# A change to a kernel

A Trainium2 kernel in raw Bass. Each change is traced through the code before it is run; then its result is given, and at the end why.

## The inputs

From the reference program:

~~~python
D_MODEL = 1024
BATCH = 1
SEQ = 512
DEPTH = 2
CTX_LEN = 256
GRID_W = 64
N_BRANCH = 4
BRANCH_WIDTH = 256
RET_HEADS = 4
RET_DK = 64
RET_DV = 64
RET_CHUNK = 128
RET_THETA = 10000.0
GLA_HEADS = 4
GLA_DK = 64
GLA_DV = 64
GLA_RANK = 16
GLA_TAU = 16.0
GLA_CHUNK = 64
GQA_HEADS = 4
GQA_KV_HEADS = 2
GQA_DH = 64
DIFF_HEADS = 4
DIFF_DQK = 32
DIFF_DV = 64
Q_BLOCK = 128
ROPE_THETA = 10000.0
D_FF = 2816
CONV_W = 3
RMS_EPS = 1e-6
IN_WIDTH = sum(w for _, w in IN_SPLITS)
kernel_name = 'hybrid_parallel_ret_gla_gqa_diff_convffn'
_drawn_inputs = setup_inputs
def setup_inputs(seed: int = 0) -> dict:
    key = jax.random.key(seed)
    ks = iter(jax.random.split(key, 32))
    def nrm(shape, s):
        return jax.random.normal(next(ks), shape, jnp.float32) * s
    L = DEPTH
    ret_logit = jnp.log(2.0 ** (5.0 + jnp.arange(RET_HEADS, dtype=jnp.float32)) - 1.0)
    return {
        'x': nrm((BATCH, SEQ, D_MODEL), 1.0),
        'c': nrm((BATCH, D_MODEL), 1.0),
        'ctx': nrm((BATCH, CTX_LEN, D_MODEL), 1.0),
        'c_ctx': nrm((D_MODEL,), 1.0),
        'w_mod': nrm((L, D_MODEL, 6 * D_MODEL), 0.5 * D_MODEL ** -0.5),
        'b_mod': nrm((L, 6 * D_MODEL), 0.02),
        'norm1': 1.0 + nrm((L, D_MODEL), 0.02),
        'norm2': 1.0 + nrm((L, D_MODEL), 0.02),
        'w_in': nrm((L, D_MODEL, IN_WIDTH), D_MODEL ** -0.5),
        'ret_decay': ret_logit[None, None, :] + nrm((L, 2, RET_HEADS), 0.1),
        'gla_gate_up': nrm((L, 2, GLA_RANK, GLA_HEADS * GLA_DK), GLA_RANK ** -0.5),
        'gla_gate_b': nrm((L, 2, GLA_HEADS * GLA_DK), 0.1),
        'gla_norm': 1.0 + nrm((L, GLA_DV), 0.02),
        'gqa_qnorm': 1.0 + nrm((L, GQA_DH), 0.02),
        'gqa_knorm': 1.0 + nrm((L, GQA_DH), 0.02),
        'dif_qnorm': 1.0 + nrm((L, DIFF_DQK), 0.02),
        'dif_knorm': 1.0 + nrm((L, DIFF_DQK), 0.02),
        'dif_lambda': nrm((L, 4, DIFF_DQK), 0.1),
        'dif_subln': 1.0 + nrm((L, DIFF_DV), 0.02),
        'w_branch': nrm((L, N_BRANCH, BRANCH_WIDTH, D_MODEL), BRANCH_WIDTH ** -0.5),
        'w_out': nrm((L, D_MODEL, D_MODEL), D_MODEL ** -0.5),
        'w_up': nrm((L, D_MODEL, 2 * D_FF), D_MODEL ** -0.5),
        'conv_w': nrm((L, CONV_W, D_FF), CONV_W ** -0.5),
        'conv_b': nrm((L, D_FF), 0.02),
        'w_down': nrm((L, D_FF, D_MODEL), D_FF ** -0.5),
    }
def setup_inputs(seed=0):
    import zlib
    import numpy as np
    out = dict(_drawn_inputs(seed))
    spreads = {}
    factors = {'norm1': 6.057,
     'norm2': 6.457,
     'gla_gate_b': 7.786,
     'gla_norm': 8.0,
     'gqa_qnorm': 8.0,
     'gqa_knorm': 8.0,
     'dif_qnorm': 8.0,
     'dif_knorm': 8.0,
     'dif_lambda': 8.0,
     'dif_subln': 8.0,
     'conv_b': 8.0}
    for name, (base, spread) in spreads.items():
        noise = np.random.default_rng([zlib.crc32(name.encode()), seed]).standard_normal(out[name].shape)
        drawn = base * np.exp(spread * noise) if base else spread * noise
        out[name] = jnp.asarray(drawn.astype(out[name].dtype))
    for name, factor in factors.items():
        out[name] = (out[name] * factor).astype(out[name].dtype)
    return out
~~~

## The kernel

This version passes the check below. Parts that the changes do not touch are left out, as marked.

~~~python
import math
from contextlib import ExitStack
import numpy as np
import concourse.bass as bass
import concourse.mybir as mybir
from concourse.alu_op_type import AluOpType as ALU
F32 = mybir.dt.float32
U8 = mybir.dt.uint8
ACT = mybir.ActivationFunctionType
AX = mybir.AxisListType.X
P = 128
D = 1024
KT = D // P
LAT, CTX = 512, 256
T = LAT + CTX
TL, TC = LAT // P, CTX // P
NT = TL + TC
DEPTH = 2
GRID_W = 64
DFF = 2816
FT = DFF // P
MODT = 6 * D // P
RANK = 16
# ... lines 24 to 29 stand in the diff
    "gla": dict(n=1, feat=[1024, 1152, 1280, 1408, 2048], nq=2, tok=[1536, 1664, 1792, 1920]),
    "gqa": dict(n=2, feat=[2080, 2208, 2336], nq=2, tok=[2464]),
    "dif": dict(n=3, feat=[2592, 2720, 2848, 2976], nq=2, tok=[3104, 3232]),
}
VA_BMOD, VA_N1, VA_N2, VA_CB, VA_ROWS = 0, MODT, MODT + KT, MODT + 2 * KT, MODT + 2 * KT + FT
VB_CW, VB_C, VB_QN, VB_ROWS = 0, 3 * FT, 3 * FT + 2 * KT, 3 * FT + 2 * KT + 4
SMALL = [("ident", P), ("ones", P), ("sum64", P), ("sum32", P), ("perm64", P), ("perm32", P),
         ("tri", 2 * P), ("rest", 2 * P), ("two", P), ("swap", P)]
def constants():
# ... lines 39 to 45 left out
    for d in (64, 32):
        c[f"sum{d}"] = (j // d == i // d).astype(f) / d
        half = d // 2
        first = i % d < half
# ... lines 50 to 53 left out
    def rot(ang, dim):
        cs, sn = np.cos(ang).astype(f).T, np.sin(ang).astype(f).T
# ... lines 56 to 58 left out
    ret = rot(np.arange(LAT, dtype=f)[:, None] * freqs, 64)
    def axial(dim):
        ax = dim // 2
        fr = f(10000.0) ** (-np.arange(0, ax, 2, dtype=f) / f(ax))
        tok = np.arange(LAT)
# ... lines 64 to 78 left out
class Tally:
    def __init__(self):
        self.count, self.at = {}, {}
    def add(self, sem, key, by=1):
        self.count[sem] = self.count.get(sem, 0) + by
        self.at[key] = (sem, self.count[sem], 0)
    def loop(self, keys, iters, by=1):
        per = {}
        for sem, key in keys:
            per[sem] = per.get(sem, 0) + by
        seen = {}
        for sem, key in keys:
            seen[sem] = seen.get(sem, 0) + by
            self.at[key] = (sem, self.count.get(sem, 0) + seen[sem], per[sem])
        for sem, n in per.items():
            self.count[sem] = self.count.get(sem, 0) + n * iters
class Chain:
    def __init__(self, eng, sem):
        self.eng, self.sem, self.n, self.it = eng, sem, 0, None
    def __call__(self, ins):
        ins.then_inc(self.sem, 1)
# ... lines 100 to 102 left out
        else:
            self.eng.wait_ge(self.sem, self.it[0] * self.it[1] + self.n)
    def enter(self, i, per):
        self.it, self.start = (i, per), self.n
    def leave(self, iters):
        i, per = self.it
        assert self.n - self.start == per, (self.n - self.start, per)
        self.n, self.it = self.start + per * iters, None
# ... lines 111 to 117 stand in the diff
        nch[0] += len(keys) * iters
    def take(key, p, ready=None, iters=1, per=0):
        fill[key] = (p, fills[p], per, ready)
        fills[p] += 1
        if ready is None:
            ev.add(f"full{p}", ("full", key))
    for l in range(depth):
        nq = NT if l < depth - 1 else TL
        if l == 0:
            for k in range(KT):
# ... lines 128 to 145 stand in the diff
                            ev.add("strip_exps", ("ste", l, h))
                    if b != "gla":
                        for n in range(len(BR[b]["feat"])):
                            if b != "ret":
                                ev.add("squares", ("qksq", l, b, n))
                                take(("qkn", l, b, n), 2)
                                ev.add("turnable", ("turnable", l, b, n))
                            take(("rope", l, b, n), 3)
# ... lines 154 to 175 left out
                    for t in range(nq):
# ... lines 177 to 188 left out
                        if b != "gla":
                            take(("o", l, b, t), 3, ("pv", l, b, t, 3))
                    if b != "gqa":
                        ev.add("o_squares", ("osq", l, b))
                        ev.add("o_roots", ("oroot", l, b))
                        if b in ("ret", "gla"):
                            ev.add("o_silu", ("osilu", l, b))
# ... lines 196 to 201 stand in the diff
                for u in range(4):
                    for b in range(4):
                        take(("g", l, u, b), b % 2, "chunk")
                    for b in range(4):
                        fill[("yb", l, u, b)] = (2 + b % 2, fills[2 + b % 2], 0, "chunk" if b == 3 else None)
                        fills[2 + b % 2] += 1
                close(fill, fills, base, 2, [k for k in fill if k[0] in ("g", "yb") and k[1] == l])
# ... lines 209 to 212 left out
                for u in range(4):
                    take(("out", l, u), u % 2, "chunk")
                close(fill, fills, base, 2, [("out", l, u) for u in range(4)])
            for k in range(KT):
                ev.add("squares", ("sq", l, which, k))
                ev.add("squares_used", ("squ", l, which, k))
            take(("norm", l, which), 2, ("squ", l, which, KT - 1))
# ... lines 220 to 226 stand in the diff
        close(fill, fills, base, FT // 2, [("up", l, u) for u in range(4)])
        ev.loop([("conv_centre", ("cc", l, u)) for u in range(2)], FT // 2)
        ev.loop([("conv_silu", ("cs", l, u)) for u in range(2)], FT // 2)
        chunks([("down", l, u, j) for u in range(4) for j in range(3)], 2)
        base = list(fills)
        for u in range(4):
            take(("down", l, u), u % 2, "chunk")
        close(fill, fills, base, 2, [("down", l, u) for u in range(4)])
    for t in range(TL):
# ... lines 236 to 241 stand in the diff
        p, n, _, ready = fill[key]
        fill[key] = (p, n, per[p], ready)
    for p in range(4):
        fills[p] = base[p] + per[p] * iters
def bass_hybrid_backbone(nc, A, out):
    ev, chunk, fill, _ = schedule()
    ctx = ExitStack()
    with ctx:
        def sb(name, shape, dt=F32):
            return ctx.enter_context(nc.sbuf_tensor(name, shape, dt))
# ... lines 252 to 259 left out
        vec = sb("vec", [P, 2 * DEPTH, P])
# ... lines 261 to 266 left out
        modv = sb("modv", [P, MODT, 2])
        arena = sb("arena", [P, 24192])
        used = [0]
        def part(n):
# ... lines 271 to 284 left out
        pair = [ctx.enter_context(nc.psum_tensor(f"pair{i}", [P, 1024], F32)) for i in range(4)]
        S = {}
        for name in (["consts", "x_in", "out_done", "chunk_done", "dve", "act", "setup"]
# ... lines 288 to 290 left out
            S[name] = ctx.enter_context(nc.semaphore(name))
        def at(key, i=0):
            sem, n, per = ev.at[key]
            return S[sem], n + per * i if per else n
        def sem(key):
            return S[ev.at[key][0]]
        def chunk_no(key, i=0):
            n, per = chunk[key]
            return n, (n + per * i if per else n)
        def slot(key):
            return ring[:, chunk[key][0] % RING]
        def landed(key, i=0):
            n, per = chunk[key]
            return S[f"landed{n % RING}"], 16 * (n // RING + 1) + (16 * (per // RING) * i if per else 0)
        def room(key, i=0):
            p, n, per, _ = fill[key]
            assert n > 0
            return S[f"freed{p}"], n + per * i if per else n
        def filled(key, i=0, ck=None):
            ready = fill[key][3]
            if ready is None:
                return at(("full", key), i)
            if ready == "chunk":
                return S["chunk_done"], chunk_no(ck or key, i)[1] + 1
            return at(ready, i)
        def emptied(key, i=0):
            p, n, per, _ = fill[key]
            return S[f"freed{p}"], n + 1 + (per * i if per else 0)
        def psum(key):
            return pair[fill[key][0]]
        def freed(key):
            return S[f"freed{fill[key][0]}"]
# ... lines 323 to 333 left out
        cs = tiny[:, 40:56].rearrange("p (s k) -> p s k", s=2)
        a1 = tiny[:, 64:96].rearrange("p (w k s) -> p w k s", w=2, k=KT)
# ... lines 336 to 342 left out
        last = DEPTH - 1
# ... lines 344 to 359 left out
        NEAR, FAR = 7 * P, 5 * P
        _, strip, pt_r = cut(6 * 256 + 2 * T, 4 * (NEAR + FAR), 2 * T)
# ... lines 362 to 364 left out
        _, prob, pt_s = cut(6 * 256 + 2 * T, 4 * T, 2 * T)
        prob = prob.rearrange("p (b m t) -> p b m t", b=2, m=2)
        pt_s = pt_s.rearrange("p (b t) -> p b t", b=2)
        G = {}
        _, bT, el, work = cut(6 * 256, 4 * T, 4 * NT, 9 * 512)
# ... lines 370 to 408 left out
        def _(sp):
            def load(key, src, i=None, k=KT, w=P, ahead=0):
                n, now = chunk_no(key, 0 if i is None else i)
                if n >= RING or i is not None:
                    if ahead >= 0:
                        sp.wait_ge(S["chunk_done"], now - RING + 1 + ahead)
                sp.dma_start(slot(key)[:, 0:k, 0:w], src).then_inc(S[f"landed{n % RING}"], 16)
            sp.dma_start(xin[:, 0:TL], A["x"].rearrange("b (t p) d -> p (b t) d", p=P)).then_inc(S["x_in"], 16)
            sp.dma_start(xin[:, TL:NT], A["ctx"].rearrange("b (t p) d -> p (b t) d", p=P)).then_inc(S["x_in"], 16)
            for l in range(DEPTH):
                wm = A["w_mod"][l].rearrange("(k p) (c n) -> c p k n", p=P, n=P)
# ... lines 420 to 435 stand in the diff
                    for u in range(4):
                        for b in range(4):
                            load(("g", l, u, b), wg[bass.ds(4 * i + u + KT * b, 1)].squeeze(0), i, ahead=b // 3)
                        load(("g", l, u, 4), wb[bass.ds(4 * i + u, 1)].squeeze(0), i, ahead=-1)
                wo = A["w_out"][l].rearrange("(k p) (c n) -> c p k n", p=P, n=P)
                with sp.Fori(0, 2) as i:
# ... lines 442 to 450 stand in the diff
                        for j in range(3):
                            k = min(8, FT - 8 * j)
                            load(("down", l, u, j), wd[bass.ds(4 * i + u, 1), :, 8 * j:8 * j + k].squeeze(0), i, k=k)
            sp.wait_ge(S["out_done"], 16 * TL)
        @block.tensor
        def _(pe):
            pe.wait_ge(S["consts"], 16 * N_CONST)
            def projection(key, rhs, width, i=0, M=P, kt=KT):
                pe.wait_ge(*room(key, i))
                acc = psum(key)
                pe.wait_ge(*landed(key, i))
                for a, b in segs(width):
                    for k in range(kt):
                        mm = pe.matmul(acc[0:M, a:b], slot(key)[:, k, 0:M], rhs[:, k, a:b], start=k == 0, stop=k == kt - 1)
                mm.then_inc(S["chunk_done"], 1)
            def token_projection(key, tiles):
                pe.wait_ge(*room(key))
                acc = psum(key)
                pe.wait_ge(*landed(key))
                for t in range(tiles):
# ... lines 471 to 476 stand in the diff
                acc = psum(("norm", l, which))
                for k in range(KT):
                    pe.wait_ge(*at(("sq", l, which, k)))
                    for a, b in segs(W[l] if which == 2 else T):
                        mm = pe.matmul(acc[:, a:b], K["ones"], sqb[:, k % 2, a:b], start=k == 0, stop=k == KT - 1)
                    mm.then_inc(sem(("squ", l, which, k)), 1)
            def prep_tiles(l, b):
                dim = 32 if b == "dif" else 64
                for n in range(len(BR[b]["feat"])):
                    w = W[l] if is_q(b, n) else T
                    if b != "ret":
                        pe.wait_ge(*room(("qkn", l, b, n)))
# ... lines 489 to 493 left out
                    pe.wait_ge(*room(("rope", l, b, n)))
# ... lines 495 to 501 left out
            def retention(l):
                b = "ret"
                def scores(t, h):
                    pe.wait_ge(*room(("s", l, b, t, h)))
# ... lines 506 to 520 left out
            def values(l, b, t, h, weights):
                pt = weights[:, h % 2].rearrange("p (m n) -> p m n", n=P)
                if h == 0:
                    pe.wait_ge(*room(("o", l, b, t)))
                acc = psum(("o", l, b, t))
                pe.wait_ge(*emptied(("s", l, b, t, h) if b == "ret" else ("pt", l, b, t, h)))
# ... lines 527 to 532 left out
            def softmax(l, b):
                maps = 2 if b == "dif" else 1
                def scores(t, h):
                    for m in range(maps):
                        pe.wait_ge(*room(("s", l, b, t, h, m)))
# ... lines 538 to 547 left out
                pe.wait_ge(*at(("turned", l, b, len(BR[b]["feat"]) - 1)))
                if b == "gqa":
                    pe.wait_ge(*room(("swap", l)))
# ... lines 551 to 558 left out
                for n, (t, h) in enumerate(order):
# ... lines 560 to 563 left out
                    pe.wait_ge(*room(("pt", l, b, t, h)))
                    acc = psum(("pt", l, b, t, h))
                    if b == "dif":
                        pe.wait_ge(*at(("dif", l, b, t, h)))
# ... lines 568 to 573 left out
            def gla(l):
                pe.wait_ge(*emptied(("f", l, "gla", 4)))
                pe.wait_ge(*emptied(("t", l, "gla", 1)))
                for t in range(NT):
                    ts = slice(t * P, (t + 1) * P)
                    pe.wait_ge(*room(("logit", l, t)))
# ... lines 580 to 582 left out
                    pe.wait_ge(*room(("ktok", l, t)))
# ... lines 584 to 587 left out
                    pe.wait_ge(*room(("cum", l, t)))
# ... lines 589 to 596 left out
                    pe.wait_ge(*room(("rest", l, t)))
# ... lines 598 to 602 left out
                    pe.wait_ge(*room(("U", l, t)))
# ... lines 604 to 610 left out
                for t in range(NQ[l]):
                    ts = slice(t * P, (t + 1) * P)
                    pe.wait_ge(*room(("diag", l, t)))
# ... lines 614 to 620 left out
                    for n in range(len(LEVELS)):
                        pe.wait_ge(*room(("lev", l, t, n)))
# ... lines 623 to 632 left out
                    pe.wait_ge(*room(("o", l, "gla", t)))
# ... lines 634 to 642 left out
                    mm.then_inc(fullsem(("o", l, "gla", t)), 1)
            def turn_outputs(l, b):
# ... lines 645 to 648 left out
                for c in range(2):
                    pe.wait_ge(*room(("y", l, b, c)))
# ... lines 651 to 655 left out
            for k in range(KT):
                if k >= 4:
                    pe.wait_ge(*room(("x", k)))
                acc = psum(("x", k))
                for t in range(NT):
                    mm = pe.transpose(acc[:, t * P:(t + 1) * P], xin[:, t, k * P:(k + 1) * P], ident)
                mm.then_inc(fullsem(("x", k)), 1)
            for i in range(2 * DEPTH):
                pe.wait_ge(*room(("vec", i)))
                acc = psum(("vec", i))
                nr = VA_ROWS if i % 2 == 0 else VB_ROWS
# ... lines 667 to 688 stand in the diff
                        prep_tiles(l, b)
                        pe.wait_ge(*emptied(("t", l, b, len(BR[b]["tok"]) - 1)))
                        pe.wait_ge(*emptied(("t", l, b, max(0, len(BR[b]["tok"]) - 2))))
                        if b == "ret":
                            retention(l)
                        else:
                            softmax(l, b)
# ... lines 696 to 701 stand in the diff
                            projection(("g", l, u, b), hT, W[l], i)
                        pe.wait_ge(*landed(("g", l, u, 4), i))
                        for b in range(4):
                            pe.wait_ge(*room(("yb", l, u, b), i))
                            acc = psum(("yb", l, u, b))
                            for x, y in segs(W[l]):
                                for k in range(2):
                                    mm = pe.matmul(acc[:, x:y], slot(("g", l, u, 4))[:, 2 * b + k], yT[:, 2 * b + k, x:y],
                                                   start=k == 0, stop=k == 1)
                            mm.then_inc(fullsem(("yb", l, u, b)) if b < 3 else S["chunk_done"], 1)
                pe.wait_ge(*at(("merged", l, 3), 1))
                with pe.Fori(0, 2) as i:
                    for u in range(4):
                        projection(("out", l, u), mT, W[l], i)
                norm(l, 2)
                pe.wait_ge(*at(("h", l, 2, KT - 1)))
# ... lines 718 to 723 stand in the diff
                        pe.wait_ge(*room(("down", l, u), i))
                        acc = psum(("down", l, u))
                        for j in range(3):
                            key = ("down", l, u, j)
                            pe.wait_ge(*landed(key, i))
                            for x, y in segs(W[l]):
                                for k in range(min(8, FT - 8 * j)):
                                    mm = pe.matmul(acc[:, x:y], slot(key)[:, k], ff[:, 8 * j + k, x:y],
                                                   start=j == 0 and k == 0, stop=8 * j + k == FT - 1)
                            mm.then_inc(S["chunk_done"], 1)
            pe.wait_ge(*emptied(("down", last, 3), 1))
            for t in range(TL):
                pe.wait_ge(*room(("final", t)))
# ... lines 737 to 741 left out
        def _(act):
            link = Chain(act, S["act"])
# ... lines 744 to 748 left out
            for k in range(KT):
                act.wait_ge(*filled(("x", k)))
                acc = psum(("x", k))
                act.activation(xT[:, k], acc[:, 0:T], ACT.Copy).then_inc(freed(("x", k)), 1)
            act.wait_ge(*emptied(("vec", 1)))
            act.activation(tiny[:, 40:56], vec[:, 1, VB_C:VB_C + 2 * KT], ACT.Silu).then_inc(S["set0"], 1)
            act.wait_ge(S["set1"], 1)
            link(act.activation(pp1, pp1, ACT.Exp))
            act.activation(lamt, lamt, ACT.Exp).then_inc(S["set2"], 1)
            act.activation(pp1, pp1, ACT.Ln, bias=1.0).then_inc(S["set3"], 1)
            def norm(l, which):
                w = W[l] if which == 2 else T
# ... lines 761 to 767 stand in the diff
                        ins = act.activation(hT[:, k, x:y], tb[:, k % 2, x:y], ACT.Identity,
                                             scale=a1[:, which - 1, k, s:s + 1],
                                             bias=modv[:, 24 * (which - 1) + k, s:s + 1])
                    ins.then_inc(sem(("h", l, which, k)), 1)
            def out_of_psum(dst, key, w, scale=1.0):
                act.wait_ge(*filled(key))
                acc = psum(key)
                act.activation(dst, acc[0:dst.shape[0], 0:w], ACT.Copy, scale=scale).then_inc(freed(key), 1)
            def softmax(l, b):
# ... lines 777 to 779 left out
                def transposed(n):
# ... lines 781 to 784 left out
                    act.wait_ge(*filled(("pt", l, b, t, h)))
                    acc = psum(("pt", l, b, t, h))
                    act.activation(pt_s[:, h % 2, lo:T], acc[:, lo:T], ACT.Copy).then_inc(freed(("pt", l, b, t, h)), 1)
                for n, (t, h) in enumerate(order):
                    lo = 0 if t < TL else LAT
                    if n >= 2:
                        act.wait_ge(*filled(("pt", l, b, *order[n - 2])))
                    for m in range(maps):
# ... lines 793 to 795 left out
                        act.activation(prob[:, h % 2, m, lo:T], pair[fill[key][0]][:, lo:T], ACT.Exp, scale=scale,
                                       bias=nmx[:, c:c + 1],
                                       accum_out=rsum[t % 2][:, 4 * m + h:4 * m + h + 1]).then_inc(freed(key), 1)
# ... lines 799 to 802 left out
            def gla(l):
                for t in range(NT):
# ... lines 805 to 808 left out
                    act.wait_ge(*filled(("cum", l, t)))
# ... lines 810 to 813 left out
                    act.activation(el[:, 2:4, t:t + 1], cum[:, 2:4, 0:1], ACT.Exp).then_inc(freed(("cum", l, t)), 1)
                    act.wait_ge(*filled(("rest", l, t)))
                    acc = psum(("rest", l, t))
                    act.activation(G["ex"], acc[:, 0:512], ACT.Exp).then_inc(freed(("rest", l, t)), 1)
# ... lines 818 to 825 left out
            for l in range(DEPTH):
                norm(l, 1)
                for b in ("ret", "gla", "gqa", "dif"):
                    for n, c in enumerate(BR[b]["feat"]):
                        w = W[l] if is_q(b, n) else T
                        M = 32 if c == 2048 else P
                        act.wait_ge(*filled(("f", l, b, n)))
                        acc = psum(("f", l, b, n))
                        act.activation(q[0:M, n, 0:w], acc[0:M, 0:w], ACT.Copy,
                                       scale=0.125 if b == "gla" and is_q(b, n) else 1.0).then_inc(freed(("f", l, b, n)), 1)
                    for n in range(len(BR[b]["tok"])):
                        nt = NQ[l] if n >= 2 else NT
                        act.wait_ge(*filled(("t", l, b, n)))
# ... lines 839 to 850 left out
                    if b in ("gqa", "dif"):
                        for n in range(len(BR[b]["feat"])):
                            w = W[l] if is_q(b, n) else T
                            act.wait_ge(*filled(("qkn", l, b, n)))
# ... lines 855 to 872 left out
                with act.Fori(0, 2) as i:
                    for u in range(4):
                        for b in range(4):
                            p, n, per, _ = fill[("yb", l, u, 1)]
                            act.wait_ge(S[f"freed{p}"], n + per * i)
                            act.wait_ge(*filled(("g", l, u, b), i))
                            acc = psum(("g", l, u, b))
                            act.activation(sig[:, b, 0:W[l]], acc[:, 0:W[l]], ACT.Sigmoid).then_inc(freed(("g", l, u, b)), 1)
                norm(l, 2)
                cb, cw = vec[:, 2 * l, VA_CB:VA_CB + FT], vec[:, 2 * l + 1, VB_CW:VB_CW + 3 * FT]
                with act.Fori(0, FT // 2) as i:
                    for u in range(2):
                        p, n, per, _ = fill[("up", l, 2 * u + 1)]
                        act.wait_ge(S[f"freed{p}"], n + per * i)
                        act.wait_ge(*filled(("up", l, 2 * u), i))
                        acc = psum(("up", l, 2 * u))
                        act.activation(conv[:, u, 0:W[l]], acc[:, 0:W[l]], ACT.Identity,
                                       scale=cw[:, bass.ds(FT + 2 * i + u, 1)],
                                       bias=cb[:, bass.ds(2 * i + u, 1)]).then_inc(sem(("cc", l, u)), 1)
                        act.wait_ge(*emptied(("up", l, 2 * u), i))
                        act.activation(conv[:, u, 0:W[l]], conv[:, u, 0:W[l]], ACT.Silu).then_inc(sem(("cs", l, u)), 1)
# ... lines 894 to 897 left out
        def _(dve):
            link = Chain(dve, S["dve"])
# ... lines 900 to 903 left out
            for i in range(2 * DEPTH):
                dve.wait_ge(*filled(("vec", i)))
                acc = psum(("vec", i))
                nr = VA_ROWS if i % 2 == 0 else VB_ROWS
                dve.tensor_copy(vec[:, i, 0:nr], acc[:, 0:nr]).then_inc(freed(("vec", i)), 1)
                dve.wait_ge(*emptied(('vec', i)))
            dve.scalar_tensor_tensor(out=pp1, in0=decay[:], scalar=-1.0, in1=decay[:], op0=ALU.mult, op1=ALU.min)
            lv = lams[:].rearrange("p (a b d) -> p a b d", b=2, d=32)
            link(dve.tensor_tensor(lv[:, :, 0], lv[:, :, 0], lv[:, :, 1], ALU.mult))
            dve.tensor_reduce(lamt, lv[:, :, 0], AX, ALU.add).then_inc(S["set1"], 1)
            dve.wait_ge(S["set3"], 1)
            link(dve.scalar_tensor_tensor(out=lg, in0=decay[:], scalar=0.0, in1=pp1, op0=ALU.min, op1=ALU.subtract))
            for l in range(DEPTH):
                init = 0.8 - 0.6 * math.exp(-0.3 * l)
# ... lines 918 to 936 stand in the diff
                    if l == 0 and which == 1:
                        dve.wait_ge(*emptied(("x", k)))
                    if k >= 2:
                        dve.wait_ge(*at(("squ", l, which, k - 2)))
                    dve.tensor_tensor(sqb[:, k % 2, 0:w], xT[:, k, 0:w], xT[:, k, 0:w], ALU.mult).then_inc(
                        sem(("sq", l, which, k)), 1)
                    dve.wait_ge(*at(('sq', l, which, k)))
                dve.wait_ge(*emptied(("norm", l, which)))
                link(dve.reciprocal(rs[:, 0:w], rs[:, 0:w]))
                for k in range(KT):
                    if k >= 2:
                        dve.wait_ge(*at(("h", l, which, k - 2)))
                    dve.tensor_tensor(tb[:, k % 2, 0:w], xT[:, k, 0:w], rs[:, 0:w], ALU.mult).then_inc(
                        sem(("scaled", l, which, k)), 1)
                    dve.wait_ge(*at(('scaled', l, which, k)))
            def prep_tiles(l, b):
                cos_sin = {"ret": 0, "gqa": 2, "dif": 4}[b]
                for n in range(len(BR[b]["feat"])):
# ... lines 955 to 957 left out
                    if b != "ret":
                        dve.tensor_tensor(prep[:, 0, 0:w], z, z, ALU.mult).then_inc(sem(("qksq", l, b, n)), 1)
# ... lines 960 to 963 left out
                        dve.scalar_tensor_tensor(out=z, in0=z, scalar=colv(l, 1, c), in1=prep[:, 1, 0:w],
                                                 op0=ALU.mult, op1=ALU.mult).then_inc(sem(("turnable", l, b, n)), 1)
                        dve.wait_ge(*at(("turnable", l, b, n)))
                    dve.wait_ge(*filled(("rope", l, b, n)))
                    acc = psum(("rope", l, b, n))
                    z = q[:, n, 0:LAT]
                    dve.tensor_tensor(prep[:, 1, 0:LAT], acc[:, 0:LAT], rope[:, cos_sin + 1], ALU.mult).then_inc(
# ... lines 971 to 976 left out
                dve.wait_ge(*at(("turned", l, b, len(BR[b]["feat"]) - 1)))
            def strips(l):
                D = dist[:, 0:NEAR]
                for h in range(4):
                    dve.tensor_scalar(e0, D, 0.0, lg[:, 8 * l + h:8 * l + h + 1], ALU.max, ALU.mult)
                    dve.tensor_scalar(e1, D, 0.0, lg[:, 8 * l + 4 + h:8 * l + 5 + h], ALU.min, ALU.mult).then_inc(
# ... lines 983 to 988 left out
            def retention(l):
                b = "ret"
                order = [(t, h) for t in range(NQ[l]) for h in range(4)]
                for n, (t, h) in enumerate(order):
# ... lines 993 to 995 left out
                    dve.wait_ge(*filled(key))
# ... lines 997 to 1004 left out
                    dve.scalar_tensor_tensor(out=pt[:, LAT:T], in0=acc[:, LAT:T], scalar=0.125, in1=far,
                                             op0=ALU.mult, op1=ALU.mult).then_inc(freed(key), 1)
# ... lines 1007 to 1010 left out
            def output(l, b, t):
                dve.wait_ge(*filled(("o", l, b, t)))
# ... lines 1013 to 1017 left out
                dve.tensor_copy(o_sb[:, t].rearrange("p (c s d) -> p c s d", s=2, d=64), src).then_inc(freed(("o", l, b, t)), 1)
                dve.wait_ge(*emptied(('o', l, b, t)))
            def softmax(l, b):
# ... lines 1021 to 1023 left out
                def maxima(n):
                    t, h = order[n]
                    lo = 0 if t < TL else LAT
                    for m in range(maps):
                        c = (h * maps + m) % 8
                        dve.wait_ge(*filled(("s", l, b, t, h, m)))
# ... lines 1030 to 1054 left out
                        sem(("dif", l, b, t, h)), 1)
# ... lines 1056 to 1080 left out
            def gla(l):
                for n in range(len(BR["gla"]["feat"])):
                    dve.wait_ge(*emptied(("f", l, "gla", n)))
                for t in range(NT):
# ... lines 1085 to 1096 left out
                    for d in range(2):
                        ins = dve.tensor_tensor(G["kd"][:, 256 * d:256 * d + 256], acc[:, 0:256],
# ... lines 1099 to 1116 left out
                            link(dve.scalar_tensor_tensor(out=G["S"][:, nxt, c], in0=G["S"][:, cur, c],
                                                          scalar=el[:, c, cur:cur + 1], in1=G["U"][:, cur, c],
                                                          op0=ALU.mult, op1=ALU.add))
                for t in range(NQ[l]):
# ... lines 1121 to 1123 left out
                    def exponents(n):
                        h = LEVELS[n]
                        for d in range(2):
                            bb = bT[:, 2 * d:2 * d + 2, ts].rearrange("p c (n s h) -> p c n s h", s=2, h=h)
                            dd = G["dd"][n % 2][:, d].rearrange("p c (n s h) -> p c n s h", s=2, h=h)
                            lo, up = bb[:, :, :, 0], bb[:, :, :, 1]
# ... lines 1130 to 1132 left out
                            ins = dve.tensor_tensor(dd[:, :, :, k_half], ref, bb[:, :, :, k_half], ALU.subtract)
                        ins.then_inc(sem(("dd", l, t, n)), 1)
                        dve.wait_ge(*at(('dd', l, t, n)))
                    def select(n):
                        dve.wait_ge(*filled(("lev", l, t, n)))
                        acc = psum(("lev", l, t, n))
                        for d in range(2):
                            ins = dve.copy_predicated(G["pt"], mask[:, d, n].unsqueeze(1).unsqueeze(1).to_broadcast([P, 2, 2, P]),
# ... lines 1141 to 1143 left out
                        ins.then_inc(freed(("lev", l, t, n)), 1)
# ... lines 1145 to 1148 left out
                    dve.wait_ge(*filled(("diag", l, t)))
                    acc = psum(("diag", l, t))
                    dve.tensor_tensor(G["pt"], acc[:].rearrange("p (s c t) -> p s c t", s=2, t=P)[:, :, 0:2],
                                      K["two"].unsqueeze(1).unsqueeze(1).to_broadcast([P, 2, 2, P]), ALU.mult).then_inc(freed(("diag", l, t)), 1)
                    dve.wait_ge(*emptied(("diag", l, t)))
                    for n in range(len(LEVELS)):
# ... lines 1155 to 1158 left out
                        dve.tensor_tensor(G["kl"][n % 2], kt, G["dd"][n % 2], ALU.mult).then_inc(sem(("qk", l, t, n)), 1)
# ... lines 1160 to 1164 left out
            def finish(l, b):
# ... lines 1166 to 1175 left out
                ins = dve.tensor_tensor(o4, o4, oss[:, 0:4 * nq].unsqueeze(2).to_broadcast([P, 4 * nq, 64]), ALU.mult)
                if b != "ret":
                    link(ins)
                    ins = dve.tensor_tensor(o4, o4, onorm[:, 0 if b == "gla" else 1, l].unsqueeze(1).to_broadcast([P, 4 * nq, 64]),
                                            ALU.mult)
                if b != "dif":
# ... lines 1182 to 1184 left out
                    ins = dve.tensor_tensor(oc, oc, v[:, 2:4, 0:nq], ALU.mult)
                ins.then_inc(sem(("onorm", l, b)), 1)
                dve.wait_ge(*at(('onorm', l, b)))
            def residual(kind, l):
                g0 = 16 if kind == "out" else 40
                segments = segs(W[l])
                with dve.Fori(0, 2) as i:
                    for u in range(4):
                        key = (kind, l, u)
                        dve.wait_ge(*filled(key, i, ck=key if kind == "out" else ("down", l, u, 2)))
                        acc = psum(key)
                        for s, (x, y) in enumerate(segments):
                            xs = xT[:, bass.ds(4 * i + u, 1), x:y].squeeze(1)
                            ins = dve.scalar_tensor_tensor(out=xs, in0=acc[:, x:y],
                                                           scalar=modv[:, bass.ds(g0 + 4 * i + u, 1), s], in1=xs,
                                                           op0=ALU.mult, op1=ALU.add)
                        ins.then_inc(freed(key), 1)
                        dve.wait_ge(*emptied(key, i))
# ... lines 1203 to 1209 stand in the diff
                        strips(l)
                    if b == "gla":
                        gla(l)
                    else:
# ... lines 1214 to 1219 stand in the diff
                    link.enter(i, per)
                    for u in range(4):
                        m = mT[:, bass.ds(4 * i + u, 1), 0:w].squeeze(1)
                        for b in range(4):
                            key = ("yb", l, u, b)
                            dve.wait_ge(*emptied(("g", l, u, b), i))
                            dve.wait_ge(*filled(key, i, ck=("g", l, u, 4)))
                            acc = psum(key)
                            if b == 0:
                                dve.tensor_tensor(m, acc[:, 0:w], sig[:, b, 0:w], ALU.mult).then_inc(freed(key), 1)
                                dve.wait_ge(*emptied(key, i))
                            else:
                                dve.tensor_tensor(prod[:, 0:w], acc[:, 0:w], sig[:, b, 0:w], ALU.mult).then_inc(freed(key), 1)
                                dve.wait_ge(*emptied(key, i))
                                ins = dve.tensor_tensor(m, m, prod[:, 0:w], ALU.add)
                                if b < 3:
                                    link(ins)
                                else:
                                    ins.then_inc(sem(("merged", l, u)), 1)
# ... lines 1239 to 1243 left out
                with dve.Fori(0, FT // 2) as i:
                    link.enter(i, 2 * len(segs(w)))
                    for u in range(2):
                        dve.wait_ge(*filled(("up", l, 2 * u), i))
# ... lines 1248 to 1250 left out
                        for x, y in segs(w):
                            left = dve.scalar_tensor_tensor(out=cu[:, x + 1:y], in0=acc[:, x:y - 1],
# ... lines 1253 to 1259 left out
                        right.then_inc(freed(("up", l, 2 * u)), 1)
                        dve.wait_ge(*emptied(('up', l, 2 * u), i))
                        dve.wait_ge(*at(("cs", l, u), i))
                        dve.wait_ge(*filled(("up", l, 2 * u + 1), i))
                        acc = psum(("up", l, 2 * u + 1))
                        dve.tensor_tensor(ff[:, bass.ds(2 * i + u, 1), 0:w].squeeze(1), cu[:, 0:w], acc[:, 0:w],
                                          ALU.mult).then_inc(freed(("up", l, 2 * u + 1)), 1)
                        dve.wait_ge(*emptied(('up', l, 2 * u + 1), i))
                    link.leave(FT // 2)
                residual("down", l)
            for t in range(TL):
                dve.wait_ge(*filled(("final", t)))
# ... lines 1272 to 1290 left out
~~~

## The check

Each version is built for the chip and then run in the instruction-level simulator with its race detector on. The run must end, and the outputs must be finite and agree with the reference within bounds. A version can fail by a data race, a semaphore race, a deadlock, NaN or inf, wrong values, a read of memory that it has not written, or a refusal by the build. The simulator fills memory that was never written with NaN and refuses most reads of bytes that still belong to an earlier tile. The race detector takes semaphore waits and drains, with what follows from them, as order. Queue order serves between TensorE's matmuls and transposes, except in the row-tile case below; on another engine it does not order a compute instruction's write after an earlier compute instruction's read, whatever the distance. It also counts as data races, when nothing orders them, two engines on one PSUM bank and 32-partition quadrant, reads included; two matmuls from different row tiles of one tiling mode into one bank and quadrant; and two Pool instructions in which different Q7 cores both read or both write the same 16 partitions, the cores being counted from each operand's start partition. A wait on an engine's compute instruction covers its earlier compute instructions. Most reads of SBUF or PSUM bytes last written under another tensor's name are refused, padding included.

## Change 1, to the kernel above

~~~diff
--- before.py
+++ after.py
@@ -24,6 +24,9 @@
 EPS = 1e-6
 GATES = 3360
 RING = 4
+MOD0 = 16
+MODCOL = 768
+BEHIND_UP = [(), (0, 1), (2, 3), ()]
 LEVELS = [64, 32, 16, 8, 4, 2, 1]
 BR = {
     "ret": dict(n=0, feat=[0, 128, 256, 384], nq=2, tok=[512, 640, 768, 896]),
@@ -111,7 +114,7 @@
 def schedule(depth=DEPTH):
     ev = Tally()
     chunk, fill, fills = {}, {}, [0] * 4
-    nch = [0]
+    nch, turn = [0], [0]
     def chunks(keys, iters=1):
         for n, key in enumerate(keys):
             chunk[key] = (nch[0] + n, len(keys) if iters > 1 else 0)
@@ -128,18 +131,23 @@
                 take(("x", k), k % 4)
             for i in range(2 * depth):
                 take(("vec", i), i % 4)
-        chunks([("mod", l, u) for u in range(4)], MODT // 4)
-        take(("mod", l), 3, "chunk")
-        ev.add("mod_ready", ("modr", l))
+        if l == 0:
+            chunks([("mod", l, u) for u in range(4)], MOD0 // 4)
+            ev.add("mod_ready", ("modr", l, 0))
+        else:
+            chunks([("modx", l, m) for m in range(4 * (FT // 2), MODT)])
+            ev.add("mod_ready", ("modr", l, 1))
         for which in (1, 2):
             if which == 2:
+                between = between_projections(l)
                 for b in ("ret", "gla", "gqa", "dif"):
-                    for n in range(len(BR[b]["feat"])):
-                        chunks([("f", l, b, n)])
-                        take(("f", l, b, n), nch[0] % 2, "chunk")
-                    for n in range(len(BR[b]["tok"])):
-                        chunks([("t", l, b, n)])
-                        take(("t", l, b, n), nch[0] % 2, "chunk")
+                    for kind in ("feat", "tok"):
+                        for n in range(len(BR[b][kind])):
+                            key = (kind[0], l, b, n)
+                            chunks([key])
+                            take(key, turn[0] % 2, "chunk")
+                            turn[0] += 1
+                            chunks([("modx", l, m) for m in between.get(key, [])])
                     if b == "ret":
                         for h in range(4):
                             ev.add("strip_exponents", ("sti", l, h))
@@ -196,6 +204,8 @@
                         ev.add("o_normed", ("onorm", l, b))
                     take(("y", l, b, 0), 0)
                     take(("y", l, b, 1), 1)
+                if l == 0:
+                    ev.add("mod_ready", ("modr", l, 1))
                 keys = [("g", l, u, b) for u in range(4) for b in range(5)]
                 chunks(keys, 2)
                 base = list(fills)
@@ -220,7 +230,10 @@
             for k in range(KT):
                 ev.add("scaled", ("scaled", l, which, k))
                 ev.add("h_ready", ("h", l, which, k))
-        chunks([("up", l, u) for u in range(4)], FT // 2)
+        keys = []
+        for u in range(4):
+            keys += [("up", l, u)] + ([("mod", l + 1, m) for m in BEHIND_UP[u]] if l + 1 < depth else [])
+        chunks(keys, FT // 2)
         base = list(fills)
         for u in range(4):
             take(("up", l, u), u, "chunk")
@@ -236,6 +249,12 @@
         take(("final", t), t)
         ev.add("final_ready", ("fr", t))
     return ev, chunk, fill, fills
+def between_projections(l):
+    keys = [(kind[0], l, b, n) for b in ("ret", "gla", "gqa", "dif") for kind in ("feat", "tok")
+            for n in range(len(BR[b][kind]))]
+    left = list(range(MOD0, MODT)) if l == 0 else []
+    extra = len(left) - len(keys)
+    return {key: [left.pop(0) for _ in range(2 if n < extra else 1)] for n, key in enumerate(keys) if left}
 def close(fill, fills, base, iters, keys):
     per = [a - b for a, b in zip(fills, base)]
     for key in keys:
@@ -420,16 +439,21 @@
                 if l == 0:
                     for u in range(4):
                         load(("mod", l, u), wm[u])
-                done = 1 if l == 0 else 0
-                with sp.Fori(0, MODT // 4 - done) as i:
-                    for u in range(4):
-                        load(("mod", l, u), wm[bass.ds(4 * i + (4 * done + u), 1)].squeeze(0), i + done)
+                    with sp.Fori(0, MOD0 // 4 - 1) as i:
+                        for u in range(4):
+                            load(("mod", l, u), wm[bass.ds(4 * i + (4 + u), 1)].squeeze(0), i + 1)
+                else:
+                    for m in range(4 * (FT // 2), MODT):
+                        load(("modx", l, m), wm[m])
+                between = between_projections(l)
                 for b in ("ret", "gla", "gqa", "dif"):
                     for kind in ("feat", "tok"):
                         for n, c in enumerate(BR[b][kind]):
                             key = (kind[0], l, b, n)
                             w = 32 if c == 2048 else P
                             load(key, w_in_v[l][:, :, c:c + w], w=w)
+                            for m in between.get(key, []):
+                                load(("modx", l, m), wm[m])
                 wg = A["w_in"][l, :, GATES:].rearrange("(k p) (c n) -> c p k n", p=P, n=P)
                 wb = A["w_branch"][l].rearrange("b (k p) (c n) -> c p (b k) n", p=P, n=P)
                 with sp.Fori(0, 2) as i:
@@ -442,9 +466,13 @@
                     for u in range(4):
                         load(("out", l, u), wo[bass.ds(4 * i + u, 1)].squeeze(0), i)
                 wu = A["w_up"][l].rearrange("(k p) (s c n) -> s c p k n", p=P, s=2, n=P)
+                if l < last:
+                    wn = A["w_mod"][l + 1].rearrange("(k p) (c n) -> c p k n", p=P, n=P)
                 with sp.Fori(0, FT // 2) as i:
                     for u in range(4):
                         load(("up", l, u), wu[u % 2, bass.ds(2 * i + u // 2, 1)].squeeze(0), i)
+                        for m in (BEHIND_UP[u] if l < last else ()):
+                            load(("mod", l + 1, m), wn[bass.ds(4 * i + m, 1)].squeeze(0), i)
                 wd = A["w_down"][l].rearrange("(k p) (c n) -> c p k n", p=P, n=P)
                 with sp.Fori(0, 2) as i:
                     for u in range(4):
@@ -471,6 +499,11 @@
                     for k in range(KT):
                         mm = pe.matmul(acc[:, t * P:(t + 1) * P], hT[:, k, t * P:(t + 1) * P], slot(key)[:, k],
                                        start=k == 0, stop=k == KT - 1)
+                mm.then_inc(S["chunk_done"], 1)
+            def modulation(key, col, i=0):
+                pe.wait_ge(*landed(key, i))
+                for k in range(KT):
+                    mm = pe.matmul(pair[3][:, col], slot(key)[:, k], cs[:, :, k], start=k == 0, stop=k == KT - 1)
                 mm.then_inc(S["chunk_done"], 1)
             def norm(l, which):
                 pe.wait_ge(*room(("norm", l, which)))
@@ -667,22 +700,28 @@
                 pe.transpose(acc[:, 0:nr], rows[0:nr, i], ident[0:nr, 0:nr]).then_inc(fullsem(("vec", i)), 1)
             pe.wait_ge(S["set0"], 1)
             for l in range(DEPTH):
-                pe.wait_ge(*room(("mod", l)))
-                acc = psum(("mod", l))
-                with pe.Fori(0, MODT // 4) as i:
-                    for u in range(4):
-                        key = ("mod", l, u)
-                        pe.wait_ge(*landed(key, i))
-                        for k in range(KT):
-                            mm = pe.matmul(acc[:, bass.ds(8 * i + 2 * u, 2)], slot(key)[:, k], cs[:, :, k], start=k == 0, stop=k == KT - 1)
-                        mm.then_inc(S["chunk_done"], 1)
+                if l == 0:
+                    pe.wait_ge(*emptied(("vec", 3)))
+                    with pe.Fori(0, MOD0 // 4) as i:
+                        for u in range(4):
+                            modulation(("mod", l, u), bass.ds(MODCOL + 8 * i + 2 * u, 2), i)
+                else:
+                    pe.wait_ge(*emptied(("up", l - 1, 3), FT // 2 - 1))
+                    for m in range(4 * (FT // 2), MODT):
+                        modulation(("modx", l, m), slice(MODCOL + 2 * m, MODCOL + 2 * m + 2))
+                between = between_projections(l)
+                def behind(key):
+                    for m in between.get(key, []):
+                        modulation(("modx", l, m), slice(MODCOL + 2 * m, MODCOL + 2 * m + 2))
                 norm(l, 1)
                 pe.wait_ge(*at(("h", l, 1, KT - 1)))
                 for b in ("ret", "gla", "gqa", "dif"):
                     for n, c in enumerate(BR[b]["feat"]):
                         projection(("f", l, b, n), hT, W[l] if is_q(b, n) else T, M=32 if c == 2048 else P)
+                        behind(("f", l, b, n))
                     for n in range(len(BR[b]["tok"])):
                         token_projection(("t", l, b, n), NQ[l] if n >= 2 else NT)
+                        behind(("t", l, b, n))
                     if b == "gla":
                         gla(l)
                     else:
@@ -696,6 +735,8 @@
                     turn_outputs(l, b)
                 pe.wait_ge(*emptied(("y", l, "dif", 0)))
                 pe.wait_ge(*emptied(("y", l, "dif", 1)))
+                if l == 0:
+                    pe.wait_ge(*at(("modr", l, 1)))
                 with pe.Fori(0, 2) as i:
                     for u in range(4):
                         for b in range(4):
@@ -718,6 +759,9 @@
                 with pe.Fori(0, FT // 2) as i:
                     for u in range(4):
                         projection(("up", l, u), hT, W[l], i)
+                        for m in (BEHIND_UP[u] if l < last else ()):
+                            pe.wait_ge(*room(("up", l, 3), i))
+                            modulation(("mod", l + 1, m), bass.ds(MODCOL + 8 * i + 2 * m, 2), i)
                 pe.wait_ge(*emptied(("up", l, 3), FT // 2 - 1))
                 with pe.Fori(0, 2) as i:
                     for u in range(4):
@@ -761,7 +805,7 @@
                 act.wait_ge(*filled(("norm", l, which)))
                 acc = psum(("norm", l, which))
                 act.activation(rs[:, 0:w], acc[:, 0:w], ACT.Sqrt, bias=eps).then_inc(freed(("norm", l, which)), 1)
-                act.wait_ge(*at(("modr", l)))
+                act.wait_ge(*at(("modr", l, 0 if l == 0 and which == 1 else 1)))
                 for k in range(KT):
                     act.wait_ge(*at(("scaled", l, which, k)))
                     for s, (x, y) in enumerate(segs(w)):
@@ -918,19 +962,20 @@
                 link(dve.tensor_tensor(neg_lam[:, l:l + 1], lamt[:, 2 * l + 1:2 * l + 2], lamt[:, 2 * l:2 * l + 1], ALU.subtract))
                 link(dve.tensor_scalar(neg_lam[:, l:l + 1], neg_lam[:, l:l + 1], -init, None, ALU.add))
                 link(dve.tensor_scalar(onorm[:, 1, l], onorm[:, 1, l], 1.0 - init, None, ALU.mult))
-            def modulation(l):
-                dve.wait_ge(*filled(("mod", l), MODT // 4 - 1, ck=("mod", l, 3)))
-                acc = psum(("mod", l))
-                dve.tensor_tensor(modv[:], acc[:, 0:2 * MODT].rearrange("p (m s) -> p m s", s=2),
-                                  vec[:, 2 * l, VA_BMOD:VA_BMOD + MODT].unsqueeze(2).to_broadcast([P, MODT, 2]),
-                                  ALU.add).then_inc(freed(("mod", l)), 1)
-                dve.wait_ge(*emptied(("mod", l)))
+            def modulation(l, part, first, end):
+                key = ("mod", l, 3) if part == 0 else ("modx", l, MODT - 1)
+                dve.wait_ge(S["chunk_done"], chunk_no(key, MOD0 // 4 - 1)[1] + 1)
+                link(dve.tensor_tensor(modv[:, first:end],
+                                       pair[3][:, MODCOL + 2 * first:MODCOL + 2 * end].rearrange("p (m s) -> p m s", s=2),
+                                       vec[:, 2 * l, VA_BMOD + first:VA_BMOD + end].unsqueeze(2).to_broadcast([P, end - first, 2]),
+                                       ALU.add))
                 for w in range(2):
-                    nv = vec[:, 2 * l, VA_N1 + KT * w:VA_N1 + KT * (w + 1)].unsqueeze(2).to_broadcast([P, KT, 2])
-                    ins = dve.scalar_tensor_tensor(out=a1[:, w], in0=modv[:, 24 * w + 8:24 * w + 16], scalar=1.0, in1=nv,
-                                                   op0=ALU.add, op1=ALU.mult)
-                ins.then_inc(sem(("modr", l)), 1)
-                dve.wait_ge(*at(('modr', l)))
+                    if first <= 24 * w + 8 < end:
+                        nv = vec[:, 2 * l, VA_N1 + KT * w:VA_N1 + KT * (w + 1)].unsqueeze(2).to_broadcast([P, KT, 2])
+                        ins = dve.scalar_tensor_tensor(out=a1[:, w], in0=modv[:, 24 * w + 8:24 * w + 16], scalar=1.0, in1=nv,
+                                                       op0=ALU.add, op1=ALU.mult)
+                ins.then_inc(sem(("modr", l, part)), 1)
+                dve.wait_ge(*at(("modr", l, part)))
             def norm(l, which):
                 w = W[l] if which == 2 else T
                 for k in range(KT):
@@ -1203,7 +1248,10 @@
                 for u in range(4):
                     dve.wait_ge(*emptied((kind, l, u), 1))
             for l in range(DEPTH):
-                modulation(l)
+                if l == 0:
+                    modulation(l, 0, 0, MOD0)
+                else:
+                    modulation(l, 1, 0, MODT)
                 norm(l, 1)
                 for b in ("ret", "gla", "gqa", "dif"):
                     if b == "ret":
@@ -1214,6 +1262,8 @@
                         prep_tiles(l, b)
                         retention(l) if b == "ret" else softmax(l, b)
                     finish(l, b)
+                if l == 0:
+                    modulation(l, 1, MOD0, MODT)
                 w = W[l]
                 per = 4 * 2
                 with dve.Fori(0, 2) as i:
~~~

### Trace

1. Hunks in order.
 - Constants `MOD0`, `MODCOL`, `BEHIND_UP`.
 - `schedule`: the fill `("mod", l)` on pair 3 goes. New chunk keys `modx` appear, the `("mod", 1, m)` chunks move in among layer 0's up chunks, `mod_ready` gets a part index, and `f`/`t` fills take pairs by `turn[0]`.
 - `between_projections`: new helper that deals out m = 16..47.
 - SP: loads in the new chunk order (`ring`, `landed*`).
 - PE: `modulation` writes `pair[3]` from column 768. New waits on vec 3, up 3 and `modr`.
 - ACT: norm waits on a part of `modr`.
 - DVE: `modulation` in two parts over `modv`, `a1`.

2. Is each column of w_mod produced once? MODT = 48 and FT // 2 = 11. Layer 0: the loop of 4 trips gives m = 0..15. `between_projections(0)` has 8 + 9 + 4 + 6 = 27 keys and 32 left, so extra = 5: the first five keys get 2 (10), the other 22 get 1, total 32, with m = 47 behind `("t", 0, "dif", 1)`. Layer 1: 11 trips of m = 0..3 give `4 * i + m` = 0..43, then modx 44..47. Columns run 768 + 2m, last 862..863, inside the 1024 of pair 3. All are covered.

3. Do chunk order, SP order and PE order agree? Projections: `chunks([key])` then modx; SP loads the key then its modx; PE runs the projection then `behind(key)`. Up loop: up0, up1, mod0, mod1, up2, mod2, mod3, up3 in all three places. That is 8 per trip, a multiple of RING = 4, so slots stay fixed and `per // RING` = 2 advances `landed` by 32 a trip. Layer 1 has 4 per trip. Chunks before the g loop of layer 0: 16 + 27 + 32 = 75, the same as the old 48 + 27. PE increments `chunk_done` once per chunk, at each `modulation` and projection end. SP waits `now - RING + 1`, the chunk that last held the slot. The orders match.

4. Do the DVE counts hit? Part 0: `("mod", 0, 3)` at trip 3 is 3 + 12 = 15, wait 16: all 16 done. Part 1: `("modx", 0, 47)` has per = 0, so the trip argument drops out and the wait is its own number plus 1. Layer 1 likewise with modx 47, after the up loop's mod chunks. A wait on the last PE instruction covers the earlier ones. `mod_ready` goes 1, 2, 3 in DVE program order, as the Tally adds it. Correct.

5. Is `a1` written before each use? Part 0 (0..16): w = 0 has 8 inside, w = 1 has 32 outside. Part 1 at layer 0 (16..48): only w = 1. Layer 1: both. Norm 1 of layer 0 reads `a1[:, 0]` and `modv` 0..7 after part 0. Norm 2 reads `modv` 24..31 and `a1[:, 1]` after part 1. The out gate 16..23 and down gate 40..47 are read later by DVE, which waited on its own `modr`. Part 1 touches neither `modv` 0..15 nor `a1[:, 0]`, so ACT's earlier reads are clear. The `link` before the `a1` instruction closes the same-engine read after write. Layer 1 overwriting `modv` comes after `residual` ends with `emptied` waits on each u. ACT's norm 2 reads precede `h`, which precedes the down chunks DVE waited for. Closed.

6. Does another pair 3 user overwrite columns 768..863 before DVE reads them? A pair is 4 KiB, two banks, so these columns lie in its second bank. Printed accesses: x and up use 0:768, yb `segs(W[l])`, rope 0:512, vec up to 128. The GLA view `(s c t)` with `[:, :, 0:2]` reaches 0..255 and 512..767, whichever pair it has. Some matmul widths of the branches (the o and GLA fills) are in left-out lines; no printed line reaches 768. `final` comes after the last read.

7. Can written bits spoil a sum in that bank? The Trainium skill's page on PSUM says a starting matmul clears bits, not data, over the bank, so finished mod columns survive a later start by up 3 or o. A mod start could hurt only an open group. Each mod group runs its 8 k contiguously, after a completed projection in another pair and outside the branch bodies. No group is split.

8. Can PE write bank 1 of pair 3 while ACT or DVE reads pair 3? The same page warns that any two engines in one bank and quadrant collide, even at different columns.
 - Layer 0 start: `emptied(("vec", 3))` covers the DVE copy, and through its room wait ACT's x 7.
 - First modx: PE has waited for `h`, hence `modr` part 0, hence DVE's read of 768..799.
 - Later branches: PE reaches the next projections after `turn_outputs`, whose opening waits are left out. For ret and gla its input `o_sb` is finished by DVE after the `output` copies, and the y copies lie in pairs 0 and 1.
 - Layer 0 part 1 read: yb writes pair 3 over 512..767, and the added `pe.wait_ge(*at(("modr", l, 1)))` stands before that loop.
 - Up loop: DVE reads up 3 of the previous trip. Trip 0 waits for the last yb fill on pair 3, trip 5 for up 3 of trip 4, trip 10 for trip 9, by `room(("up", l, 3), i)`. Up 3 of the same trip is issued after the mod matmuls.
 - Layer 1 start: `emptied(("up", 0, 3), 10)`. After modx 47, PE goes to norm on pair 2 and then waits for `h`, past DVE's read.
 Each site has its wait.

9. Does removing the fill break `freed3`? Both the `take` and the DVE increment went. The next user, rope, waits for vec 3's count, and its overlap with the modulation read is excluded by `h`. Consistent.

10. Does the change of pair parity for f/t matter? `turn` alternates 0, 1 without gaps, 27 per layer, so layer 1 starts on pair 1. All readers go through `fill`. The waits on the last two tok fills still name both pairs where there are two, and gqa has one. In `gla`, waits on f 4 and t 1 are by key. Closes.

11. Can a cycle form? DVE part 1 waits for modx 47, which PE issues before dif's body. PE waits for `modr` part 1 only after issuing dif's outputs, which DVE needs for `finish`. In the up loop, up 3 of trip i - 1 needs only chunks already issued, and SP runs at most 4 chunks ahead with nothing waiting out of order. No cycle.

12. Are operands legal? The mod matmul is K = 128, M = 128, N = 2 into one bank, fp32. `pair[3]` keeps its name. Register-based columns use the same `bass.ds` form as before. `cs` in `tiny` was also read at layer 1 before the change.

13. Weighing: no fault found on the printed lines. The riskiest access is the mod matmul in the up loop, in the bank DVE reads for up 3; `pe.wait_ge(*room(("up", l, 3), i))` orders it. What remains is an unseen pair 3 width past 768. The forecast is a pass.

Verdict before the run: it passes the check (chance of passing: 86 in 100).

### Result

The version passed the check.

## Why change 1 passed

A near version failed with a data race:

~~~text
PsumBankConflict: PSUM bank conflict (core 0): PE WRITE(pair3) and the earlier DVE READ(pair3) both use PSUM bank 7, partitions 0-31, and nothing orders them: the earlier instruction is DVE instruction #859 and engine PE is only synchronized with DVE instructions through #858.
Prior Instruction I-11538 : DVE TensorTensor wait:S[chunk_done]>=75 out=[dt.float32@modv_set+32:[[96, 128], [1, 64]]] in=[dt.float32@pair3_set+800:[[1024, 128], [1, 64]], dt.float32@vec_set+16:[[512, 128], [1, 32], [0, 2]]] op=AluOpType.add  update:S[dve]++1
[cut]
~~~

From that version to this one:

~~~diff
--- before.py
+++ after.py
@@ -27,4 +27,5 @@
 MOD0 = 16
 MODCOL = 768
+BEHIND_UP = [(), (0, 1), (2, 3), ()]
 LEVELS = [64, 32, 16, 8, 4, 2, 1]
 BR = {
@@ -232,5 +233,5 @@
         keys = []
         for u in range(4):
-            keys += [("up", l, u)] + ([("mod", l + 1, u)] if l + 1 < depth else [])
+            keys += [("up", l, u)] + ([("mod", l + 1, m) for m in BEHIND_UP[u]] if l + 1 < depth else [])
         chunks(keys, FT // 2)
         base = list(fills)
@@ -471,6 +472,6 @@
                     for u in range(4):
                         load(("up", l, u), wu[u % 2, bass.ds(2 * i + u // 2, 1)].squeeze(0), i)
-                        if l < last:
-                            load(("mod", l + 1, u), wn[bass.ds(4 * i + u, 1)].squeeze(0), i)
+                        for m in (BEHIND_UP[u] if l < last else ()):
+                            load(("mod", l + 1, m), wn[bass.ds(4 * i + m, 1)].squeeze(0), i)
                 wd = A["w_down"][l].rearrange("(k p) (c n) -> c p k n", p=P, n=P)
                 with sp.Fori(0, 2) as i:
@@ -706,4 +707,5 @@
                             modulation(("mod", l, u), bass.ds(MODCOL + 8 * i + 2 * u, 2), i)
                 else:
+                    pe.wait_ge(*emptied(("up", l - 1, 3), FT // 2 - 1))
                     for m in range(4 * (FT // 2), MODT):
                         modulation(("modx", l, m), slice(MODCOL + 2 * m, MODCOL + 2 * m + 2))
@@ -734,4 +736,6 @@
                 pe.wait_ge(*emptied(("y", l, "dif", 0)))
                 pe.wait_ge(*emptied(("y", l, "dif", 1)))
+                if l == 0:
+                    pe.wait_ge(*at(("modr", l, 1)))
                 with pe.Fori(0, 2) as i:
                     for u in range(4):
@@ -756,6 +760,7 @@
                     for u in range(4):
                         projection(("up", l, u), hT, W[l], i)
-                        if l < last:
-                            modulation(("mod", l + 1, u), bass.ds(MODCOL + 8 * i + 2 * u, 2), i)
+                        for m in (BEHIND_UP[u] if l < last else ()):
+                            pe.wait_ge(*room(("up", l, 3), i))
+                            modulation(("mod", l + 1, m), bass.ds(MODCOL + 8 * i + 2 * m, 2), i)
                 pe.wait_ge(*emptied(("up", l, 3), FT // 2 - 1))
                 with pe.Fori(0, 2) as i:
~~~

The message points to the layer 0 boundary into the gate loop. DVE's `modulation(l, 1, MOD0, MODT)` reads `pair[3]` columns 800 to 863. A pair is 1024 fp32 columns, two 2 KiB banks, so these columns lie in bank 7. After dif's outputs, PE's next writes to pair 3 are the `yb` fills with odd b, and over `segs(W[l])` they reach columns 512 to 767, the same bank. The bytes are disjoint, but the checker, like the Trainium skill's page on PSUM, counts two engines in one bank and quadrant as a conflict.

The passing version has PE wait before that loop: `pe.wait_ge(*at(("modr", l, 1)))` under `if l == 0`. That increment comes from a DVE instruction after the read, so the wait covers it.

The near version lacked the line. Its message names the DVE instruction #859, which reads `pair3_set+800` after `S[chunk_done]>=75`, and says PE was synchronized only through #858. The count 75 is 16 + 27 + 32 chunks, the last being `("modx", 0, 47)`. The message does not identify the PE instruction. The first odd `yb` write is the likely one, since it is PE's first write to pair 3 in program order after dif's outputs. Adding only this wait to the near version was not run.

On a chip. No chip run of this version is shown, and a pass in the simulator leaves that open.

The trace in hindsight. The forecast was right. Step 8 decided it: it named the part 1 read, the `yb` writes at 512..767 and the added `modr` wait. The near run's message confirms that read and bank. Step 3's 75 chunks agrees with `chunk_done>=75`.

Step 6's "vec up to 128" is only a loose bound: `nr` is 48 + 16 + 22 = 86 or 66 + 16 + 4 = 86.

Step 7 is false in "after a completed projection in another pair": the first 16 groups of layer 0 follow the vec transposes, vec 3 in pair 3 itself. No group is left open there.

Steps 6 and 8 rested on left-out lines for the o and GLA widths and the waits in `turn_outputs`. The pass settles those for the simulator.

When a result is parked in spare columns of a PSUM pair that other fills still use, check by bank, not by column, that other engines' reads and writes in that bank are ordered against the write and against the read of the parked columns.
